# A change to a kernel

A Trainium2 kernel in raw Bass. Each change is traced through the code before it is run; then its result is given, and at the end why.

## The inputs

From the reference program:

~~~python
D_MODEL = 1024
BATCH = 1
SEQ = 512
DEPTH = 2
DEC_BATCH = 8
DEC_SEQ = 8
PAST_LEN = 256
PAGE_SIZE = 128
N_EVEN = (DEPTH + 1) // 2
N_ODD = DEPTH // 2
A_WIDTH = D_MODEL // 2
A_GROUP = 16
A_GROUPS = A_WIDTH // A_GROUP
A_STATE = 64
B_WIDTH = D_MODEL // 2
B_DK = 128
B_HEADS = B_WIDTH // B_DK
B_CHUNK = 64
D_MIX_AB = A_WIDTH + B_WIDTH
AB_COLS = A_WIDTH + 4 * B_WIDTH
C_HEADS = 8
C_HEAD_DIM = D_MODEL // C_HEADS // 2
C_VDIM = 2 * C_HEAD_DIM
C_COLS = 3 * C_HEADS * C_VDIM
Q_BLOCK = 128
REL_BUCKETS = 32
REL_MAX_DIST = 128
PEER_HEADS = 8
N_KEYS = 128
N_EXPERTS = N_KEYS * N_KEYS
PEER_TOPK = 16
PEER_QDIM = 256
PEER_BLOCK = 256
PLE_DIM = 256
EPS = 1e-6
kernel_name = 'hybrid_s5_hgrn2_diffattn_peer_step'
~~~

The reference program's inputs, by name, type and shape:

~~~text
x_prompt: float32 [1, 512, 1024]
x_sample: float32 [8, 8, 1024]
p_prompt: float32 [2, 1, 512, 256]
p_sample: float32 [2, 8, 8, 256]
state_s5_re: float32 [1, 8, 32, 64]
state_s5_im: float32 [1, 8, 32, 64]
state_hgrn: float32 [1, 8, 4, 128, 128]
cache_k: float32 [1, 20, 128, 8, 128]
cache_v: float32 [1, 20, 128, 8, 128]
page_table: int32 [8, 2]
norm_mix: float32 [2, 1024]
norm_ffn: float32 [2, 1024]
norm_ple: float32 [2, 1024]
w_in_ab: float32 [1, 1024, 2560]
w_out_ab: float32 [1, 1024, 1024]
s5_a_re: float32 [1, 32, 64]
s5_a_im: float32 [1, 32, 64]
s5_log_dt: float32 [1, 32]
s5_b_re: float32 [1, 32, 64, 16]
s5_b_im: float32 [1, 32, 64, 16]
s5_c_re: float32 [1, 32, 16, 64]
s5_c_im: float32 [1, 32, 16, 64]
s5_d: float32 [1, 512]
s5_glu_w: float32 [1, 512, 512]
s5_glu_b: float32 [1, 512]
hgrn_lower_bounds: float32 [2, 512]
hgrn_norm: float32 [1, 128]
w_in_c: float32 [1, 1024, 3072]
w_out_c: float32 [1, 1024, 1024]
c_q_norm: float32 [1, 2, 64]
c_k_norm: float32 [1, 2, 64]
c_lam_q1: float32 [1, 64]
c_lam_k1: float32 [1, 64]
c_lam_q2: float32 [1, 64]
c_lam_k2: float32 [1, 64]
c_subln: float32 [1, 128]
rel_bias: float32 [32, 8]
peer_wq: float32 [2, 1024, 2048]
peer_keys: float32 [2, 8, 2, 128, 128]
peer_u: float32 [2, 16384, 1024]
peer_v: float32 [2, 16384, 1024]
ple_proj: float32 [2, 256, 1024]
ple_gate: float32 [2, 1024, 1024]
~~~

## The kernel

This version passes the check below. Parts that the changes do not touch are left out, as marked.

~~~python
import math
from contextlib import ExitStack
import concourse.bass as bass
import concourse.mybir as mybir
import numpy as np
P = 128
D = 1024
DC = D // P
TP = 512
NB, TS = 8, 8
T = TP + NB * TS
HALF = T // 2
# ... lines 13 to 27 left out
CH = 64
NCH = TP // CH
CHD = 64
H = 8
# ... lines 32 to 35 left out
PH = 8
PK = 16
# ... lines 38 to 48 left out
class Stage:
    def __init__(self, nc, name):
        self.nc, self.name, self.sems = nc, name, []
        self.ctx = ExitStack()
    def __enter__(self):
        self.ctx.__enter__()
        return self
    def __exit__(self, *exc):
        self.ctx.__exit__(*exc)
        if exc[0] is None and self.sems:
            self.nc.clear_and_free_semaphores(self.sems)
            self.nc.all_engine_barrier()
    def sem(self, name):
        self.sems.append(self.nc.alloc_semaphore(f"{self.name}_{name}"))
        return self.sems[-1]
    def sb(self, name, shape, dt=F32):
        return self.ctx.enter_context(self.nc.sbuf_tensor(f"{self.name}_{name}", shape, dt))
    def ps(self, name, shape, dt=F32):
        return self.ctx.enter_context(self.nc.psum_tensor(f"{self.name}_{name}", shape, dt))
    def block(self):
        return self.nc.Block()
def store(eng, dr, dst, src):
    dr["n_stored"] += 1
    return eng.dma_start(dst, src).then_inc(dr["stored"], 16)
def wait_apart(eng, sem, value, column):
    eng.wait_ge(sem, value)
    eng.tensor_tensor(column, column, column, ALU.mult)
def halves(ap, n=T):
    return ap.rearrange("p (a n) -> p a n", a=2)
def at(ap, i):
    return ap[:, bass.ds(i, 1)].rearrange("p a n -> p (a n)")
def grouped(eng, count, size, body):
    for k in range(size):
        body(0, k, True)
    if count > size:
        with eng.Fori(1, count // size) as i:
            for k in range(size):
                body(i, k, False)
def paired(eng, count, body):
    grouped(eng, count, 2, body)
def looped(eng, count, body):
    body(0, True)
    with eng.Fori(1, count) as t:
# ... lines 92 to 94 left out
def take_high_act(act, high, x):
    return act.activation(high.bitcast(F32R), x, ACT.Copy)
def leave_rest(eng, rest, x, high):
    return eng.tensor_tensor(rest.bitcast(F32R), x, high, ALU.subtract)
# ... lines 99 to 101 left out
        dve.drain()
        yield leave_rest(dve, parts[:, REST, c, :], x[:, c, :], parts[:, HIGH, c, :])
def multiply_split(pe, out, weights, moving, n, start, stop):
    for m, (wp, xp) in enumerate(PRODUCTS):
        for a in range(n):
# ... lines 107 to 135 stand in the diff
            @block.vector
            def _(dve):
                def one(i, k, first):
# ... lines 139 to 144 stand in the diff
                        evacuate(dve, i * K + k - 2, k)
                grouped(dve, n_out, K, one)
                if evac_on == "dve":
                    for n in (n_out - 2, n_out - 1):
                        evacuate(dve, n, n % 2)
            @block.gpsimd
            def _(pool):
                def one(i, k, first):
                    pool.wait_ge(high_ready, i * K + k + 1)
                    leave_rest(pool, w_rest[:, k, :], w[:, k, :], w_high[:, k, :]).then_inc(rest_ready, 1)
                grouped(pool, n_out, K, one)
            @block.tensor
            def _(pe):
                def multiply(i, k, first):
                    pe.wait_ge(rest_ready, i * K + k + 1)
                    if not (first and k < 2):
                        pe.wait_ge(evacuated, i * K + k - 1)
                    for c in range(n_in):
                        if first and k == 0 and not is_split:
                            pe.wait_ge(x_ready, c + 1)
                        last = multiply_split(
                            pe, lambda a: acc[:, k % 2, a, 0:HALF],
                            lambda part: (w_high, w_rest)[part][:, k, c * P:(c + 1) * P],
                            lambda part, a: x[:, part, c, a * HALF:(a + 1) * HALF], 2, c == 0, c == n_in - 1)
                    last.then_inc(multiplied, 1)
                grouped(pe, n_out, K, multiply)
            if evac_on == "act":
# ... lines 172 to 177 stand in the diff
    return evac
def add_to(buf):
    def evac(eng, o, res):
# ... lines 181 to 187 stand in the diff
            whole = sq
        rstd = st.sb("rstd", [P, T])
        tot = st.ps("tot", [P, 2, 512])
        squared = st.sem("squared")
        summed = st.sem("summed")
# ... lines 193 to 198 stand in the diff
                    act.activation(sq[:, c, :], x[:, c, :], ACT.Square).then_inc(squared, 1)
                act.wait_ge(summed, 1)
                act.activation(halves(rstd[:]), tot[:, :, 0:HALF], ACT.Sqrt, bias=eps, scale=1.0 / D)\
                   .then_inc(rooted, 1)
            @block.tensor
            def _(pe):
                for c in range(DC):
                    pe.wait_ge(squared, c + 1)
                    for a in range(2):
                        last = pe.matmul(tot[:, a, 0:HALF], ones, sq[:, c, a * HALF:(a + 1) * HALF],
                                         start=(c == 0), stop=(c == DC - 1))
                last.then_inc(summed, 1)
            @block.vector
            def _(dve):
                dve.wait_ge(rooted, 1)
                dve.reciprocal(rstd[:], rstd[:])
                dve.drain()
                for c in range(DC):
                    dve.scalar_tensor_tensor(out=whole[:, c, :], in0=x[:, c, :], scalar=gain[:, c:c + 1],
                                             in1=rstd[:], op0=ALU.mult, op1=ALU.mult)
                    dve.drain()
                    take_high(dve, out[:, HIGH, c, :], whole[:, c, :]).then_inc(high_ready, 1)
            @block.gpsimd
            def _(pool):
# ... lines 223 to 229 stand in the diff
        collect = st.sb("collect", [P, 2 * rows])
        spread = st.sb("spread", [rows, rows * size])
        rstd = st.sb("rstd", [rows, T])
        rstd_parts = st.sb("rstd_parts", [rows, 2, T])
        tot = st.ps("tot", [rows, 2, 512])
        wide = st.ps("wide", [P, 2, 2, 512])
        masks_ready = st.sem("masks_ready")
        squared = st.sem("squared")
        summed = st.sem("summed")
        rooted = st.sem("rooted")
        inverted = st.sem("inverted")
# ... lines 241 to 246 stand in the diff
                    if c >= 2:
                        act.wait_ge(summed, c - 1)
                    act.activation(sq[:, c % 2, :], buf[:, c, :], ACT.Square).then_inc(squared, 1)
                act.wait_ge(summed, n)
                act.activation(halves(rstd[:]), tot[:, :, 0:HALF], ACT.Sqrt, bias=eps[0:rows, :], scale=1.0 / size)\
                   .then_inc(rooted, 1)
            @block.tensor
            def _(pe):
                pe.wait_ge(masks_ready, 1)
                for c in range(n):
                    pe.wait_ge(squared, c + 1)
                    for a in range(2):
                        last = pe.matmul(tot[:, a, 0:HALF], collect[:, rows - c * per:2 * rows - c * per],
# ... lines 260 to 272 left out
            def _(dve):
                dve.memset(collect[:], 0.0)
                dve.drain()
                for k in range(per):
                    dve.memset(collect[k * size:(k + 1) * size, rows + k:rows + k + 1], 1.0)
                dve.tensor_copy(spread[:].bitcast(F32R).rearrange("r (s m) -> r s m", m=size),
                                ident[0:rows, 0:rows].unsqueeze(2).to_broadcast([rows, rows, size]))
# ... lines 280 to 291 left out
def linear_by_token(nc, name, w_dram, n_cols, x, out, tile, n_tiles):
    n_half = n_cols // 512
    with Stage(nc, name) as st:
# ... lines 295 to 297 left out
        w_landed = [st.sem(f"w_landed{c}") for c in range(DC)]
        w_ready = st.sem("w_ready")
        multiplied = st.sem("multiplied")
        evacuated = st.sem("evacuated")
        rows = [min(tile, T - t * tile) for t in range(n_tiles)]
        with st.block() as block:
            @block.sync
            def _(sp):
                for c in range(DC):
                    sp.dma_start(w[:, c, :], w_dram[:, c, :]).then_inc(w_landed[c], 16)
            @block.vector
            def _(dve):
                for c in range(DC):
                    dve.wait_ge(w_landed[c], 16)
                    for last in split_on(dve, w_split[:, :, c:c + 1, :], w[:, c:c + 1, :], 1):
                        last.then_inc(w_ready, 1)
            @block.tensor
            def _(pe):
                for t, m in enumerate(rows):
# ... lines 317 to 326 left out
                    last.then_inc(multiplied, 1)
            @block.scalar
            def _(act):
                for t, m in enumerate(rows):
                    act.wait_ge(multiplied, t + 1)
                    act.activation(out[0:m, t, :].rearrange("p (a n) -> p a n", a=n_half),
                                   acc[0:m, t % 2, :, :], ACT.Copy).then_inc(evacuated, 1)
def s5(nc, dr, cst, u, cat):
    with ExitStack() as outer:
        def sb(name, shape):
            return outer.enter_context(nc.sbuf_tensor(f"s5_{name}", shape, F32))
# ... lines 338 to 343 left out
        with Stage(nc, "s5b") as st:
# ... lines 345 to 356 left out
            landed = st.sem("landed")
# ... lines 358 to 365 left out
            with st.block() as block:
                @block.sync
                def _(sp):
                    sp.dma_start(par[:], dr["s5_par"]).then_inc(landed, 16)
                    sp.dma_start(braw[:], dr["s5_b"]).then_inc(b_landed, 16)
                    sp.dma_start(ct[:], dr["s5_c"]).then_inc(c_landed, 16)
                    sp.dma_start(h0[:], dr["s5_h0"]).then_inc(landed, 16)
                    sp.wait_ge(landed, 32)
                @block.scalar
                def _(act):
                    act.wait_ge(landed, 32)
# ... lines 377 to 448 left out
                def _(pe):
                    for q in range(4):
                        pe.wait_ge(bb_ready, q + 1)
                        if q >= 2:
                            pe.wait_ge(copied, 2 * (q - 1))
                        for r in range(2):
                            for j in range(4):
                                last = pe.transpose(tr[:, q % 2, r, j, :], bb[:, r, j, :], cst["ident"])
                            last.then_inc(turned, 1)
# ... lines 458 to 501 left out
        with Stage(nc, "s5s") as st:
# ... lines 503 to 521 left out
            with st.block() as block:
# ... lines 523 to 590 left out
                def _(dve):
                    def take_y(q):
                        dve.wait_ge(h_used, 4 * q + 4)
                        res = cy[:, q % 2, :, :]
# ... lines 595 to 630 left out
                        dve.tensor_tensor(hi, hi, gi, ALU.add).then_inc(h_ready, 1)
                        dve.drain()
                        if s % 4 == 3 and s > 3:
                            take_y(s // 4 - 1)
                    take_y(3)
# ... lines 636 to 653 stand in the diff
                    dve.tensor_tensor(y, yg[:], y, ALU.mult)
def hgrn(nc, dr, cst, q, f, g, v, cat):
    NC9 = NCH + 1
    with Stage(nc, "hg") as st:
        k = st.sb("k", [P, BH, T])
# ... lines 659 to 684 left out
        def spans(buf, m):
# ... lines 686 to 690 left out
        with st.block() as block:
            @block.sync
            def _(sp):
                sp.dma_start(lbs[:], dr["hgrn_lb"]).then_inc(lb_in, 16)
                sp.wait_ge(lb_in, 16)
            @block.scalar
            def _(act):
                act.wait_ge(lb_max, 1)
                act.activation(lbs[:], lbs[:], ACT.Exp).then_inc(lb_exp, 1)
                act.activation(f[:], f[:], ACT.Sigmoid).then_inc(sig, 1)
# ... lines 701 to 709 left out
            def _(dve):
# ... lines 711 to 733 left out
                def collect(n, h):
# ... lines 735 to 738 left out
                    for c0, cn, bank in lots:
                        src = sps[:, i % 2, bank, 0:cn * CH].rearrange("p (c t) -> p c t", t=CH)
# ... lines 741 to 799 left out
        S = st.sb("S", [P, BH, P])
# ... lines 801 to 822 left out
            def _(sp):
                sp.dma_start(S0[:], dr["hgrn_s0"]).then_inc(s0_in, 16)
                sp.wait_ge(s_done, NCH)
                store(sp, dr, dr["out_hgrn_p"], S[:])
                sp.wait_ge(s_done, NCH + BH)
                store(sp, dr, dr["out_hgrn_s"], S0[:])
                sp.wait_ge(dr["stored"], 16 * dr["n_stored"])
# ... lines 830 to 936 left out
            def _(dve):
                dve.tensor_tensor(cat[:, 4:8, :], cat[:, 4:8, :], g[:], ALU.mult)
class Activities:
    def __init__(self, st, dr, layer, x, first_key, bufs, split):
        self.x, self.key0, self.bufs, self.split = x, first_key, bufs, split
        self.src = dr["peer_ut"][layer]
# ... lines 943 to 948 left out
        self.gelued = st.sem("gelued")
# ... lines 950 to 955 left out
    def load(self, sp, u, k, first):
        src = self.src[self._keys(sp, u)]
        if not first:
            if self.split:
                sp.wait_ge(self.u_split, u - self.bufs + 1)
            else:
                sp.wait_ge(self.s_ready, (u - self.bufs + 1) * UK)
        sp.dma_start(self.ut[:, k, :, :], src.rearrange("j p n -> p j n")).then_inc(self.u_in[k], 16)
    def store(self, sp, u, k):
        dst = self.dst[self._keys(sp, u)]
        sp.wait_ge(self.gelued, (u + 1) * UK)
# ... lines 967 to 974 left out
        for last in split_on(dve, self.ut_split[:, k].unsqueeze(2).rearrange("p a c j n -> p a c (j n)"),
                             self.ut[:, k].unsqueeze(1).rearrange("p c j n -> p c (j n)"), 1):
            last.then_inc(self.u_split, 1)
    def score(self, pe, u, i, k, j):
# ... lines 979 to 983 left out
        if not (isinstance(u, int) and u == 0):
            pe.wait_ge(self.gelued, u * UK + j + 1 - UK)
# ... lines 986 to 997 left out
    def gelu(self, act, u, i, k, j, first):
# ... lines 999 to 1001 left out
        act.activation(halves(self.s[:, k, j, :]), self.ps[:, j, :, 0:HALF], ACT.Gelu_apprx_tanh)\
           .then_inc(self.gelued, 1)
def peer(nc, dr, cst, layer, norm, h):
    nm = f"p{layer}"
    with ExitStack() as outer:
        xn = outer.enter_context(nc.sbuf_tensor(f"{nm}_xn", [P, 2, DC, T], F32))
        with ExitStack() as middle:
            sel = middle.enter_context(nc.sbuf_tensor(f"{nm}_sel", [P, 3, TPAD], F32))
# ... lines 1010 to 1019 stand in the diff
def select_experts(nc, dr, cst, layer, nm, q, sel, x):
    NQ = 2 * PH
    with Stage(nc, f"{nm}s") as st:
        keys = st.sb("keys", [P, NQ, P])
        qs = st.sb("qs", [P, NQ, P])
# ... lines 1025 to 1028 left out
        cand = st.sb("cand", [P, PH, PK * PK])
        work2 = work[:].rearrange("p (h c) n -> p h (c n)", c=2)
        sv = st.sb("sv", [P, PH, PK])
        pos = st.sb("pos", [P, PH, PK], U32)
        ab = st.sb("ab", [P, 2, PH, PK], U32)
        abf = st.sb("abf", [P, 2, PH, PK])
        eq = cand[:].rearrange("p h (k a) -> p h k a", a=PK)
        res = st.sb("res", [P, 3, PH, PK])
        sm = st.sb("sm", [P, PH])
        sc = st.ps("sc", [P, NQ, P])
        acts = Activities(st, dr, layer, x, 0, SEL_UNITS, False)
# ... lines 1040 to 1053 left out
        with st.block() as block:
            @block.sync
            def _(sp):
                sp.dma_start(keys[:], dr["peer_keys"][layer]).then_inc(keys_in, 16)
# ... lines 1058 to 1068 left out
            def _(pool):
                pool.memset(q[:, :, T:TPAD], 0.0).then_inc(padded, 1)
            @block.scalar
            def _(act):
                act.wait_ge(padded, 1)
                def stage(t):
                    act.activation(qs[:], q[:, :, bass.ds(t * P, P)], ACT.Copy).then_inc(staged, 1)
                def tile(t, first, last=False):
# ... lines 1077 to 1083 left out
                    act.activation(res[:, 2, :, :], sv[:], ACT.Exp).then_inc(gates_exp, 1)
                    act.wait_ge(turned, t + 1)
                    act.activation(sel[:, :, bass.ds(t * P, P)], tr, ACT.Copy).then_inc(kept, 1)
# ... lines 1087 to 1090 left out
            def _(pe):
# ... lines 1092 to 1097 left out
                def tile(t, first, last_tile=False):
# ... lines 1099 to 1106 left out
                    pe.wait_ge(acts.gelued, (t * SEL_UNITS + units(last_tile)) * UK)
# ... lines 1108 to 1182 left out
def spread_gates(nc, dr, cst, layer, nm, sel, xn):
    NQ4 = TB // 4
    DEPTH = 4
    with Stage(nc, f"{nm}g") as st:
# ... lines 1187 to 1196 left out
        multiplied = st.sem("multiplied")
        taken = st.sem("taken")
        grid_out = [st.sem(f"grid_out{k}") for k in range(2)]
        with st.block() as block:
# ... lines 1201 to 1204 left out
            def _(dve):
                def batch(i, k, first):
# ... lines 1207 to 1210 left out
                    for r in range(NQ4):
                        if not (first and k == 0 and r < DEPTH):
                            dve.wait_ge(multiplied, tb * NQ4 + r + 1 - DEPTH)
# ... lines 1214 to 1222 left out
            def _(pool):
                def batch(i, k, first):
# ... lines 1225 to 1229 left out
                    for r in range(NQ4):
                        if not (first and k == 0 and r < DEPTH):
                            wait_apart(pool, multiplied, tb * NQ4 + r + 1 - DEPTH, spare[:, r:r + 1])
# ... lines 1233 to 1238 left out
            def _(pe):
                def batch(i, k, first):
                    tb = i * 2 + k
                    for r in range(NQ4):
# ... lines 1243 to 1252 left out
                        last.then_inc(multiplied, 1)
                paired(pe, NTB, batch)
            @block.scalar
            def _(act):
                def batch(i, k, first):
                    tb = i * 2 + k
                    for r in range(NQ4):
# ... lines 1260 to 1263 left out
                        act.wait_ge(multiplied, tb * NQ4 + r + 1)
                        act.activation(grid[:, k, :, 4 * r:4 * r + 4].rearrange("p j w -> p w j"), gp[:, r % 2, :, :],
                                       ACT.Copy).then_inc(taken, 1)
# ... lines 1267 to 1290 left out
def all_experts(nc, dr, cst, layer, nm, xn, h):
    S = N_STORED
    with Stage(nc, f"{nm}e") as st:
# ... lines 1294 to 1312 left out
        gelued = st.sem("gelued")
# ... lines 1314 to 1324 left out
        with st.block() as block:
            @block.sync
            def _(sp):
                def load_gates(gs):
                    sp.dma_start(gt[:], gs.rearrange("b p n -> p b n")).then_inc(g_in, 16)
                def load(n, k, i, first, fresh):
# ... lines 1331 to 1366 left out
            def _(pe):
                def score(n, k):
                    for j in range(JB):
                        m = (n - S) * JB + j
                        pe.wait_ge(u_split, m + 1)
                        if not (isinstance(n, int) and m < 2):
                            pe.wait_ge(gelued, m - 1)
# ... lines 1374 to 1409 left out
            def _(act):
# ... lines 1411 to 1418 left out
                def gelus(n, k, last=False):
                    for j in range(JB):
# ... lines 1421 to 1423 left out
                        act.activation(halves(act_s[:, j, :]), s_ps[:, j % 2, :, 0:HALF],
                                       ACT.Gelu_apprx_tanh).then_inc(gelued, 1)
# ... lines 1426 to 1496 left out
            def _(dve):
                def gate(j):
                    return gt[:].rearrange("p b (j n) -> p j b n", j=JB)[:, j]
                def weigh(n, k, i, j, fresh):
# ... lines 1501 to 1503 left out
                    if fresh:
                        dve.wait_ge(gelued, (n - S) * JB + j + 1)
# ... lines 1506 to 1511 left out
                    dve.tensor_tensor(by_batch, by_batch, gate(j), ALU.mult).then_inc(gated, 1)
# ... lines 1513 to 1528 left out
                with dve.Fori(1, S // 2) as i:
                    step(i * 2 - 1, 1, i - 1, False)
                    step(i * 2, 0, i, False)
                step(S - 1, 1, S // 2 - 1, False)
                with dve.Fori(S // 2, NJB // 2) as i:
                    step(i * 2, 0, i, True)
                    step(i * 2 + 1, 1, i, True)
                for c in range(DC):
                    add(NJB - 1, c)
# ... lines 1538 to 1561 stand in the diff
        rep = st.sb("rep", [33, H, P])
        hot = st.sb("hot", [33, BW])
        line = st.sb("line", [P, 2, BW])
        ps = st.ps("ps", [P, 2, 2, 512])
        landed = st.sem("landed")
        spread = st.sem("spread")
        multiplied = st.sem("multiplied")
        copied = st.sem("copied")
        written = [st.sem(f"written{k}") for k in range(2)]
        with st.block() as block:
            @block.sync
            def _(sp):
                sp.dma_start(rb[:], dr["rel_bias"]).then_inc(landed, 16)
                sp.dma_start(hot[:], dr["bucket_hot"]).then_inc(landed, 16)
                for n in range(H):
                    sp.wait_ge(copied, n + 1)
                    sp.dma_start(dr["bias_rows"][n], line[:, n % 2, :]).then_inc(written[n % 2], 16)
                for k in range(2):
                    sp.wait_ge(written[k], 16 * H // 2)
            @block.vector
            def _(dve):
                dve.wait_ge(landed, 32)
                dve.tensor_copy(rep[:], rb[:].unsqueeze(2).to_broadcast([33, H, P])).then_inc(spread, 1)
            @block.tensor
            def _(pe):
                pe.wait_ge(spread, 1)
                for n in range(H):
                    if n >= 2:
                        pe.wait_ge(copied, n - 1)
                    for a in range(2):
                        last = pe.matmul(ps[:, n % 2, a, 0:BW // 2], rep[:, n, :], hot[:, a * BW // 2:(a + 1) * BW // 2],
                                         start=True, stop=True)
                    last.then_inc(multiplied, 1)
            @block.scalar
            def _(act):
                for n in range(H):
                    act.wait_ge(multiplied, n + 1)
                    if n >= 2:
                        act.wait_ge(written[n % 2], 16 * (n // 2))
                    act.activation(line[:, n % 2, :].rearrange("p (a n) -> p a n", a=2), ps[:, n % 2, :, 0:BW // 2], ACT.Copy)\
                       .then_inc(copied, 1)
def attention(nc, dr, cst, qk, v, out):
    with ExitStack() as outer:
        lam = outer.enter_context(nc.sbuf_tensor("at_lam", [P, 4], F32))
        with Stage(nc, "al") as st:
# ... lines 1607 to 1609 left out
            landed = st.sem("landed")
            summed = st.sem("summed")
            exped = st.sem("exped")
            with st.block() as block:
                @block.sync
                def _(sp):
                    sp.dma_start(lv[:], dr["c_lam"]).then_inc(landed, 16)
                    sp.wait_ge(landed, 16)
                @block.vector
                def _(dve):
                    dve.wait_ge(landed, 16)
# ... lines 1621 to 1633 left out
                def _(act):
                    act.wait_ge(summed, 1)
                    act.activation(s2[:], s2[:], ACT.Exp).then_inc(exped, 1)
        prompt_attention(nc, dr, cst, qk, v, out, lam)
        sample_attention(nc, dr, cst, qk, v, out, lam)
def prompt_attention(nc, dr, cst, qk, v, out, lam):
# ... lines 1640 to 1644 left out
    def early(m, least):
# ... lines 1646 to 1663 left out
    with Stage(nc, "pa") as st:
# ... lines 1665 to 1687 left out
        with st.block() as block:
            @block.sync
            def _(sp):
                def load(i, k, first):
                    n = i * 2 + k
                    src = dr["bias_skew"][bass.ds(n if first else sp.snap(n), 1)]
                    if not first:
                        sp.wait_ge(sc_read, (n - 1) * NQB)
                    sp.dma_start(bias[:, k, :], src.rearrange("a p n -> p (a n)")).then_inc(bias_in[k], 16)
# ... lines 1697 to 1705 left out
            def _(pool):
                def stage(i, k, first):
                    n = i * 2 + k
                    if not first:
                        pool.wait_ge(o_ready, (n - 1) * NQB)
                    pool.tensor_copy(qs[:, k, :], qk[:, bass.ds(n, 1), 0:TP].rearrange("p a n -> p (a n)"))
                    pool.tensor_copy(ks[:, k, :], qk[:, bass.ds(n + H, 1), 0:TP].rearrange("p a n -> p (a n)"))
                    pool.tensor_copy(vs[:, k, :, :], v[:, 0:NQB, bass.ds(n * P, P)]).then_inc(staged, 1)
                paired(pool, H, stage)
# ... lines 1715 to 1745 left out
                def start(n, k, qb):
                    score(n, k, qb)
                    score(*after(n, k, qb))
# ... lines 1749 to 1789 left out
            def _(act):
# ... lines 1791 to 1804 left out
                def keep_output(n, k, qb):
                    act.wait_ge(o_ready, n * NQB + qb + 1)
                    act.activation(out[:, bass.ds(n, 1), qb * P:(qb + 1) * P].rearrange("p a n -> p (a n)"),
                                   o_ps[:, qb % 2, 0:P], ACT.Copy).then_inc(o_taken, 1)
# ... lines 1809 to 1815 left out
def sample_attention(nc, dr, cst, qk, v, out, lam):
    NP = PAST // PAGE
    with Stage(nc, "sa") as st:
# ... lines 1819 to 1837 left out
        landed = st.sem("landed")
# ... lines 1839 to 1853 left out
        with st.block() as block:
            @block.sync
            def _(sp):
                sp.dma_start(pages[:], dr["pages"]).then_inc(landed, 16)
                for n in range(H):
                    for c in range(2):
                        sp.dma_start(bpast[n * 16 + c * TS:n * 16 + (c + 1) * TS, :], dr["bias_past"][n])\
                          .then_inc(landed, 16)
                sp.wait_ge(landed, 16 * (1 + 2 * H))
                sp.wait_ge(dr["stored"], 16 * dr["n_stored"])
# ... lines 1864 to 1884 left out
            def _(dve):
                dve.wait_ge(landed, 16 * (1 + 2 * H))
# ... lines 1887 to 1924 left out
            def _(act):
                def keep_keys(b):
                    for g in range(NG):
# ... lines 1928 to 1931 left out
                        act.activation(kt[:, b % 2, h0:h0 + 4, page * PAGE:(page + 1) * PAGE], k_ps[:, g % 2, :, :],
                                       ACT.Copy).then_inc(kt_ready, 1)
                keep_keys(0)
                for b in range(NB):
# ... lines 1936 to 1941 left out
                    act.activation(at_[0:NB * TS, 2, :], t_ps[0:NB * TS, 2, :], ACT.Copy).then_inc(at_ready, 1)
# ... lines 1943 to 1945 left out
                    act.activation(osb[:], o_ps[:], ACT.Copy).then_inc(o_copied, 1)
            @block.tensor
            def _(pe):
# ... lines 1949 to 1960 left out
                for b in range(NB):
# ... lines 1962 to 1977 left out
                    pe.transpose(t_ps[0:NK, 2, :], a[:, PAST:PAST + NK], cst["ident"]).then_inc(turned, 1)
# ... lines 1979 to 1990 left out
def program(nc, dr, upto=99, dumps=None):
    with ExitStack() as ctx:
        def sb(name, shape, dt=F32):
            return ctx.enter_context(nc.sbuf_tensor(name, shape, dt))
        h = sb("h", [P, DC, T])
        small = sb("small", [P, sum(CONST_COLS.values())])
        ident = sb("ident", [P, P])
        ones = sb("ones", [P, P])
# ... lines 1999 to 2001 left out
        eps = sb("eps", [P, 1])
        cst = dict(ident=ident[:], ones=ones[:], iota=iota[:], part=part[:], eps=eps[:],
# ... lines 2004 to 2012 left out
        with Stage(nc, "init") as st:
            landed = st.sem("landed")
            with st.block() as block:
                @block.sync
                def _(sp):
                    sp.dma_start(h[:], dr["xT"]).then_inc(landed, 16)
                    for dst, src in ((small, "small"), (ident, "ident"), (map_rows, "map_rows"),
                                     (iota, "iota"), (part, "part")):
                        sp.dma_start(dst[:], dr[src]).then_inc(landed, 16)
                    sp.wait_ge(landed, 6 * 16)
                @block.vector
                def _(dve):
                    dve.memset(ones[:], 1.0)
                    dve.memset(eps[:], EPS)
                    dve.wait_ge(landed, 6 * 16)
                    dve.tensor_scalar(cst["subln"], cst["subln"], 1.0 - LAM_INIT, None, ALU.mult)
# ... lines 2029 to 2036 stand in the diff
            if dumps is not None and name in dumps:
                with Stage(nc, "d" + name) as st:
                    with st.block() as block:
                        @block.sync
                        def _(sp):
                            store(sp, dr, dumps[name], buf[:])
                            sp.wait_ge(dr["stored"], 16 * dr["n_stored"])
        if upto >= 1:
            with ExitStack() as c0:
                whole = c0.enter_context(nc.sbuf_tensor("xn_whole", [P, DC, T], F32))
                cat = c0.enter_context(nc.sbuf_tensor("cat", [P, DC, T], F32))
                with ExitStack() as c1:
                    u = c1.enter_context(nc.sbuf_tensor("u", [P, 4, T], F32))
                    seg = c1.enter_context(nc.sbuf_tensor("seg_mask", [P, L5], F32))
                    cst["seg_mask"] = seg[:]
                    with Stage(nc, "seg") as st:
                        with st.block() as block:
                            @block.vector
                            def _(dve):
                                dve.memset(seg[:], 1.0)
                                dve.drain()
# ... lines 2058 to 2065 stand in the diff
                    q, f, g = [qfg[:, n * BH:(n + 1) * BH, :] for n in range(3)]
                    v = c1.enter_context(nc.sbuf_tensor("hg_v", [CH, NCH + 1, BH * P], F32))
                    chunk_mask = c1.enter_context(nc.sbuf_tensor("chunk_mask", [P, BH * T], F32))
                    level_mask = c1.enter_context(nc.sbuf_tensor("level_mask", [CH, 7, CH], F32))
                    seq_mask = c1.enter_context(nc.sbuf_tensor("seq_mask", [CH, NB], F32))
                    cst.update(chunk_mask=chunk_mask[:], level_mask=level_mask[:], seq_mask=seq_mask[:])
                    with ExitStack() as c2:
                        xn = parts(c2, "xn_hgrn")
                        with Stage(nc, "hgm") as st:
                            landed = st.sem("landed")
                            high_ready = st.sem("high_ready")
                            with st.block() as block:
                                @block.sync
                                def _(sp):
                                    sp.dma_start(level_mask[:], dr["level_mask"]).then_inc(landed, 16)
                                    sp.dma_start(seq_mask[:], dr["seq_mask"]).then_inc(landed, 16)
                                    sp.wait_ge(landed, 32)
                                @block.vector
                                def _(dve):
                                    for c in range(DC):
                                        take_high(dve, xn[:, HIGH, c, :], whole[:, c, :]).then_inc(high_ready, 1)
                                    dve.memset(chunk_mask[:], 1.0)
                                    dve.drain()
                                    m = chunk_mask[:].rearrange("p (h n) -> p h n", h=BH)
                                    for cols, n in ((slice(0, TP), CH), (slice(TP, T), TS)):
                                        starts = m[:, :, cols].rearrange("p h (c t) -> p h c t", t=n)[:, :, :, 0:1]
                                        dve.memset(starts, 0.0)
                                @block.gpsimd
                                def _(pool):
                                    for c in range(DC):
                                        pool.wait_ge(high_ready, c + 1)
                                        leave_rest(pool, xn[:, REST, c, :], whole[:, c, :], xn[:, HIGH, c, :])
                        linear(nc, "inqfg", dr["w_in_qfg"], DC, 3 * BH, xn, "act", to_buffer(qfg))
                        linear_by_token(nc, "inv", dr["w_in_i"], BH * P, xn, v, CH, NCH + 1)
                    if upto >= 2:
                        hgrn(nc, dr, cst, q, f, g, v, cat)
                if upto >= 2:
                    dump("cat", cat)
                if upto >= 3:
                    linear(nc, "outab", dr["w_out_ab"], DC, DC, cat, "dve", add_to(h), is_split=False)
        dump("h0", h)
        if upto >= 4:
            peer(nc, dr, cst, 0, norm, h)
            dump("h1", h)
        if upto >= 5:
            ple(nc, dr, cst, 0, norm, h)
            dump("h2", h)
        if upto >= 6:
            bias_lines(nc, dr, cst)
            with ExitStack() as c0:
                o = c0.enter_context(nc.sbuf_tensor("att_o", [P, H, T], F32))
                with ExitStack() as c1:
                    qk = c1.enter_context(nc.sbuf_tensor("qk", [P, 2 * H, T], F32))
# ... lines 2119 to 2135 stand in the diff
            dump("h4", h)
            ple(nc, dr, cst, 1, norm, h)
        with nc.Block() as block:
            @block.sync
            def _(sp):
                store(sp, dr, dr["out_y"], h[:])
                sp.wait_ge(dr["stored"], 16 * dr["n_stored"])
# ... lines 2143 to 2232 left out
    dr = {}
    for name, a in arrays.items():
        dr[name] = nc.dram_tensor(f"{name}_dram", a.shape, mybir.dt.from_np(a.dtype), kind="ExternalInput").ap()
    for name, shape in OUTPUTS.items():
        dr[name] = nc.dram_tensor(name, shape, F32, kind="ExternalOutput").ap()
# ... lines 2238 to 2264 left out
~~~

## The check

Each version is built for the chip and then run in the instruction-level simulator with its race detector on. The run must end, and the outputs must be finite and agree with the reference within bounds. A version can fail by a data race, a semaphore race, a deadlock, NaN or inf, wrong values, a read of memory that it has not written, or a refusal by the build. The simulator fills memory that was never written with NaN and refuses most reads of bytes that still belong to an earlier tile.

## Change 1, to the kernel above

~~~diff
--- before.py
+++ after.py
@@ -107,29 +107,50 @@
             last = pe.matmul(out(a), weights(wp).bitcast(F32R), moving(xp, a).bitcast(F32R),
                              start=start and m == 0, stop=stop and m == len(PRODUCTS) - 1)
     return last
-def linear(nc, name, w_dram, n_in, n_out, rhs, evac_on, evac, is_split=True):
+class Linear:
     K = 4
-    with Stage(nc, name) as st:
-        w = st.sb("w", [P, K, n_in * P])
-        w_high = st.sb("w_high", [P, K, n_in * P])
-        w_rest = st.sb("w_rest", [P, K, n_in * P])
+    def __init__(self, nc, name, w_dram, n_in, n_out):
+        self.w_dram, self.n_in, self.n_out = w_dram, n_in, n_out
+        self.st = Stage(nc, name)
+        self.started = False
+    def __enter__(self):
+        st, K = self.st.__enter__(), self.K
+        self.w = st.sb("w", [P, K, self.n_in * P])
+        self.w_high = st.sb("w_high", [P, K, self.n_in * P])
+        self.w_rest = st.sb("w_rest", [P, K, self.n_in * P])
+        self.w_landed = [st.sem(f"w_landed{k}") for k in range(K)]
+        self.multiplied = st.sem("multiplied")
+        return self
+    def __exit__(self, *exc):
+        self.st.__exit__(*exc)
+    def _load(self, sp, n, k):
+        src = self.w_dram[bass.ds(n, 1)]
+        if not isinstance(n, int):
+            sp.wait_ge(self.multiplied, n - self.K + 1)
+        sp.dma_start(self.w[:, k, :], src.rearrange("a p n -> p (a n)")).then_inc(self.w_landed[k], 16)
+    def start(self, sp):
+        self.started = True
+        for k in range(self.K):
+            self._load(sp, k, k)
+    def run(self, rhs, evac_on, evac, is_split=True, x_landed=None):
+        st, K, n_in, n_out = self.st, self.K, self.n_in, self.n_out
+        w, w_high, w_rest = self.w, self.w_high, self.w_rest
+        w_landed, multiplied = self.w_landed, self.multiplied
         x = rhs if is_split else st.sb("x", [P, 2, n_in, T])
         acc = st.ps("acc", [P, 2, 2, 512])
-        w_landed = [st.sem(f"w_landed{k}") for k in range(K)]
         high_ready = st.sem("high_ready")
         rest_ready = st.sem("rest_ready")
         x_ready = st.sem("x_ready")
-        multiplied = st.sem("multiplied")
         evacuated = st.sem("evacuated")
         with st.block() as block:
             @block.sync
             def _(sp):
-                def load(i, k, first):
-                    src = w_dram[bass.ds(i * K + k if first else sp.snap(i * K + k), 1)]
-                    if not first:
-                        sp.wait_ge(multiplied, i * K + k - K + 1)
-                    sp.dma_start(w[:, k, :], src.rearrange("a p n -> p (a n)")).then_inc(w_landed[k], 16)
-                grouped(sp, n_out, K, load)
+                if not self.started:
+                    self.start(sp)
+                if n_out > K:
+                    with sp.Fori(1, n_out // K) as i:
+                        for k in range(K):
+                            self._load(sp, sp.snap(i * K + k), k)
             def evacuate(eng, n, k):
                 eng.wait_ge(multiplied, n + 1)
                 evac(eng, n, acc[:, k % 2, :, 0:HALF]).then_inc(evacuated, 1)
@@ -139,6 +160,8 @@
                     dve.wait_ge(w_landed[k], i * 16 + 16)
                     take_high(dve, w_high[:, k, :], w[:, k, :]).then_inc(high_ready, 1)
                     if first and k == 0 and not is_split:
+                        if x_landed:
+                            dve.wait_ge(x_landed, 16)
                         for last in split_on(dve, x, rhs, n_in):
                             last.then_inc(x_ready, 1)
                     if evac_on == "dve" and not (first and k < 2):
@@ -172,6 +195,9 @@
                 @block.scalar
                 def _(act):
                     grouped(act, n_out, K, lambda i, k, first: evacuate(act, i * K + k, k))
+def linear(nc, name, w_dram, n_in, n_out, rhs, evac_on, evac, is_split=True):
+    with Linear(nc, name, w_dram, n_in, n_out) as lin:
+        lin.run(rhs, evac_on, evac, is_split)
 def to_buffer(buf, first=0, func=ACT.Copy):
     def evac(eng, o, res):
         return eng.activation(halves(at(buf, o + first)), res, func)
@@ -181,7 +207,7 @@
         dst = halves(at(buf, o))
         return eng.tensor_tensor(dst, dst, res, ALU.add)
     return evac
-def rmsnorm(nc, name, x, out, whole, gain, ones, eps):
+def rmsnorm(nc, name, x, out, whole, gain, ones, eps, meanwhile):
     with Stage(nc, name) as st:
         sq = st.sb("sq", [P, DC, T])
         if whole is None:
@@ -193,6 +219,10 @@
         rooted = st.sem("rooted")
         high_ready = st.sem("high_ready")
         with st.block() as block:
+            @block.sync
+            def _(sp):
+                if meanwhile:
+                    meanwhile(sp)
             @block.scalar
             def _(act):
                 for c in range(DC):
@@ -223,7 +253,7 @@
                 for c in range(DC):
                     pool.wait_ge(high_ready, c + 1)
                     leave_rest(pool, out[:, REST, c, :], whole[:, c, :], out[:, HIGH, c, :])
-def headnorm(nc, name, buf, n, per, ident, gain, eps):
+def headnorm(nc, name, buf, n, per, ident, gain, eps, meanwhile=None):
     rows, size = n * per, P // per
     with Stage(nc, name) as st:
         sq = st.sb("sq", [P, 2, T])
@@ -241,6 +271,10 @@
         widened = st.sem("widened")
         scaled = st.sem("scaled")
         with st.block() as block:
+            @block.sync
+            def _(sp):
+                if meanwhile:
+                    meanwhile(sp)
             @block.scalar
             def _(act):
                 for c in range(n):
@@ -636,18 +670,19 @@
         tables.close()
         with Stage(nc, "s5g") as st:
             yg = st.sb("yg", [P, 4, T])
-            gelued = st.sem("gelued")
+            lin = st.ctx.enter_context(Linear(nc, "glu", dr["w_glu"], 4, 4))
             with st.block() as block:
                 @block.scalar
                 def _(act):
-                    act.activation(yg[:], y, ACT.Gelu_apprx_tanh).then_inc(gelued, 1)
+                    act.activation(yg[:], y, ACT.Gelu_apprx_tanh)
                 @block.sync
                 def _(sp):
+                    lin.start(sp)
                     store(sp, dr, dr["out_s5"], ends[:])
                     sp.wait_ge(dr["stored"], 16 * dr["n_stored"])
             def gate(eng, o, res):
                 return eng.activation(halves(at(y, o)), res, ACT.Sigmoid, bias=cst["s5_glu_b"][:, bass.ds(o, 1)])
-            linear(nc, "glu", dr["w_glu"], 4, 4, yg, "act", gate, is_split=False)
+            lin.run(yg, "act", gate, is_split=False)
             with st.block() as block:
                 @block.vector
                 def _(dve):
@@ -1010,10 +1045,10 @@
             with ExitStack() as inner:
                 whole = inner.enter_context(nc.sbuf_tensor(f"{nm}_whole", [P, DC, T], F32))
                 q = inner.enter_context(nc.sbuf_tensor(f"{nm}_q", [P, 2 * PH, TPAD], F32))
-                norm(1, layer, xn, whole)
-                linear(nc, f"{nm}q", dr["w_peer_q"][layer], DC, 2 * PH, xn, "act",
-                       lambda eng, o, res: eng.activation(
-                           q[:, bass.ds(o, 1), 0:T].rearrange("p a (b n) -> p (a b) n", b=2), res, ACT.Copy))
+                with Linear(nc, f"{nm}q", dr["w_peer_q"][layer], DC, 2 * PH) as lin:
+                    norm(1, layer, xn, whole, lin.start)
+                    lin.run(xn, "act", lambda eng, o, res: eng.activation(
+                        q[:, bass.ds(o, 1), 0:T].rearrange("p a (b n) -> p (a b) n", b=2), res, ACT.Copy))
                 select_experts(nc, dr, cst, layer, nm, q, sel, whole)
             spread_gates(nc, dr, cst, layer, nm, sel, xn)
         all_experts(nc, dr, cst, layer, nm, xn, h)
@@ -1538,24 +1573,25 @@
 def ple(nc, dr, cst, layer, norm, h):
     with ExitStack() as ctx:
         xn = ctx.enter_context(nc.sbuf_tensor(f"ple{layer}_xn", [P, 2, DC, T], F32))
-        norm(2, layer, xn)
         gate = ctx.enter_context(nc.sbuf_tensor(f"ple{layer}_gate", [P, DC, T], F32))
         emb = ctx.enter_context(nc.sbuf_tensor(f"ple{layer}_emb", [P, 2, T], F32))
-        with Stage(nc, f"ple{layer}i") as st:
-            landed = st.sem("landed")
-            with st.block() as block:
-                @block.sync
-                def _(sp):
-                    sp.dma_start(emb[:], dr["pT"][layer]).then_inc(landed, 16)
-                    sp.wait_ge(landed, 16)
-        linear(nc, f"ple{layer}g", dr["w_ple_g"][layer], DC, DC, xn, "act", to_buffer(gate, func=ACT.Sigmoid))
+        early = ctx.enter_context(Stage(nc, f"ple{layer}i"))
+        landed = early.sem("landed")
+        gating = ctx.enter_context(Linear(nc, f"ple{layer}g", dr["w_ple_g"][layer], DC, DC))
+        proj = ctx.enter_context(Linear(nc, f"ple{layer}p", dr["w_ple_p"][layer], 2, DC))
+        def loads(sp):
+            gating.start(sp)
+            sp.dma_start(emb[:], dr["pT"][layer]).then_inc(landed, 16)
+            proj.start(sp)
+        norm(2, layer, xn, meanwhile=loads)
+        gating.run(xn, "act", to_buffer(gate, func=ACT.Sigmoid))
         def evac(eng, o, res):
             buf = halves(at(gate, o))
             eng.tensor_tensor(buf, buf, res, ALU.mult)
             eng.drain()
             dst = at(h, o)
             return eng.tensor_tensor(dst, dst, at(gate, o), ALU.add)
-        linear(nc, f"ple{layer}p", dr["w_ple_p"][layer], 2, DC, emb, "dve", evac, is_split=False)
+        proj.run(emb, "dve", evac, is_split=False, x_landed=landed)
 def bias_lines(nc, dr, cst):
     with Stage(nc, "bl") as st:
         rb = st.sb("rb", [33, H])
@@ -2029,8 +2065,8 @@
         def gain(kind, layer):
             n = (kind * 2 + layer) * DC
             return cst["gains"][:, n:n + DC]
-        def norm(kind, layer, out, whole=None):
-            rmsnorm(nc, f"n{kind}{layer}", h, out, whole, gain(kind, layer), cst["ones"], cst["eps"])
+        def norm(kind, layer, out, whole=None, meanwhile=None):
+            rmsnorm(nc, f"n{kind}{layer}", h, out, whole, gain(kind, layer), cst["ones"], cst["eps"], meanwhile)
         def parts(ctx, name):
             return ctx.enter_context(nc.sbuf_tensor(name, [P, 2, DC, T], F32))
         def dump(name, buf):
@@ -2058,8 +2094,9 @@
                                 dve.memset(seg[:, TP:L5].rearrange("p (b e) -> p b e", e=SEG)[:, :, 0:1], 0.0)
                     with ExitStack() as c2:
                         xn = parts(c2, "xn_s5")
-                        norm(0, 0, xn, whole)
-                        linear(nc, "inu", dr["w_in_u"], DC, 4, xn, "act", to_buffer(u))
+                        with Linear(nc, "inu", dr["w_in_u"], DC, 4) as lin:
+                            norm(0, 0, xn, whole, lin.start)
+                            lin.run(xn, "act", to_buffer(u))
                     s5(nc, dr, cst, u, cat)
                 with ExitStack() as c1:
                     qfg = c1.enter_context(nc.sbuf_tensor("hg_qfg", [P, 3 * BH, T], F32))
@@ -2119,17 +2156,18 @@
                     v = c1.enter_context(nc.sbuf_tensor("att_v", [P, NT, D], F32))
                     with ExitStack() as c2:
                         xn = parts(c2, "xn_att")
-                        norm(0, 1, xn)
-                        linear(nc, "inqk", dr["w_in_qk"], DC, 2 * H, xn, "act", to_buffer(qk))
+                        with Linear(nc, "inqk", dr["w_in_qk"], DC, 2 * H) as lin:
+                            norm(0, 1, xn, meanwhile=lin.start)
+                            lin.run(xn, "act", to_buffer(qk))
                         for a in range(2):
                             cols = slice(a * D // 2, (a + 1) * D // 2)
                             linear_by_token(nc, f"incv{a}", dr["w_in_v"][:, :, cols], D // 2, xn, v[:, :, cols], P, NT)
                     headnorm(nc, "qkn", qk, 2 * H, 2, cst["ident"],
                              lambda c: cst["qk_norm"][:, c // H:c // H + 1], cst["eps"])
                     attention(nc, dr, cst, qk, v, o)
-                headnorm(nc, "sub", o, H, 1, cst["ident"], lambda c: cst["subln"], cst["eps"])
-                dump("o", o)
-                linear(nc, "outc", dr["w_out_c"], DC, DC, o, "dve", add_to(h), is_split=False)
+                with Linear(nc, "outc", dr["w_out_c"], DC, DC) as lin:
+                    headnorm(nc, "sub", o, H, 1, cst["ident"], lambda c: cst["subln"], cst["eps"], lin.start)
+                    lin.run(o, "dve", add_to(h), is_split=False)
             dump("h3", h)
         if upto >= 7:
             peer(nc, dr, cst, 1, norm, h)
~~~

### Trace

1. The hunks in order.
 - `linear` becomes class `Linear`. `w`, `w_high`, `w_rest`, `w_landed[k]` and `multiplied` are made in `__enter__`. The first four weight DMAs move to `start`. `x`, `acc` and the other semaphores are made in `run`.
 - `run` gains `x_landed`, awaited on the vector engine before `split_on`.
 - A wrapper `linear` keeps the old signature.
 - `rmsnorm` and `headnorm` gain `meanwhile`, run on a sync block.
 - `s5g` drops semaphore `gelued`, enters a `Linear` in `st.ctx`, and starts its loads beside the gelu.
 - `peer` opens the query `Linear` around the norm.
 - `ple` opens `early`, `gating` and `proj` together. One `loads` issues their first DMAs during the norm, and the wait on `landed` moves to the vector engine.
 - `norm` forwards `meanwhile`.
 - `inu`, `inqk` and `outc` open a `Linear` around their norm, and `dump("o", o)` goes.

2. Do the weight loads keep their count? `start` calls `_load(sp, k, k)` for k = 0..3 with plain ints, so `if not isinstance(n, int)` skips the wait. `run` then does `with sp.Fori(1, n_out // K)` and passes `sp.snap(i * K + k)`.
 - n_out = 16, first trip i = 1, k = 0: tile 4 waits `multiplied >= 4 - 4 + 1 = 1`, so tile 0 in slot 0 is finished. Middle, i = 2, k = 3: tile 11 waits 8, so tile 7 is done. Last, i = 3, k = 3: tile 15 waits 12, so tile 11 is done.
 - The old value was `i * K + k - K + 1`, the same number.
 - The vector engine waits `w_landed[k] >= i * 16 + 16`. There is one DMA per slot and trip, and each slot's next load sits behind `multiplied`, so no two DMAs in flight share a semaphore. This meets the Trainium skill's DMA page warning of one semaphore per slot.
 - For n_out = 4 (`inu`, `glu`), `if n_out > K` is false and only the four started loads exist. The vector engine's `grouped` also makes one round. Counts agree.

3. Can a started flag go wrong? The wrapper never calls `start`, so `if not self.started: self.start(sp)` issues the four loads inside `run`, as before. With `start` called earlier, `run` issues only the loop. No slot is loaded twice.

4. DMA in flight across a stage's end: does the norm's `clear_and_free_semaphores(self.sems)` touch a semaphore that a weight DMA is raising? The list is per `Stage`: `squared`, `summed`, `rooted`, `high_ready` for the norm. `w_landed` and `multiplied` belong to the `Linear`'s own `Stage`, cleared only at its exit. By then the vector engine has waited every `w_landed` at its full value. Closed by `self.sems.append(...)` on separate objects.

5. Are the bytes under the early DMA free? `w` is allocated before the norm's `sq` and `rstd` and lives past them, so the two sets are disjoint while both live. Earlier owners of those bytes ended in a stage with an exit barrier. In `s5g`, `tables.close()` precedes the allocation; the freed tables were used in `s5s`, whose exit calls `all_engine_barrier()` before the loads issue. `yg` was already written from this point.

6. `s5g` without `gelued`: is `yg` read before the gelu finishes? The only printed use of `gelued` was its increment; no printed wait met it. The reader is `split_on(dve, x, rhs, n_in)` in the next block, so the end of a block must order it. Other passing code rests on that: `dve.tensor_tensor(cat[:, 4:8, :], cat[:, 4:8, :], g[:], ALU.mult)` ends the `hgg` stage with no semaphore and thus no exit barrier, though the `split_on` of `outab` reads `cat` in the next block. What the end of a block waits for is the builder's business, but the reader's ordering is unchanged by the removed increment.

7. `s5g` now has an empty `sems`, so its own exit has no barrier. `lin` sits in `st.ctx`, and its exit runs inside `self.ctx.__exit__`, clearing and issuing a barrier after the last multiplication block. `y` and `ends` are not freed before it. On sync, the loads precede `store(...)` and the wait on `dr["stored"]`; neither depends on the other.

8. `ple`: is `emb` read before it lands? The DMA is `.then_inc(landed, 16)`. The only printed reader is `split_on(dve, x, rhs, n_in)` in `proj.run`, behind `dve.wait_ge(x_landed, 16)`. PE and pool take `x` and the split weights only. One DMA raises `landed`, so 16 means it has landed. The wait stands behind `take_high` of tile 0, which needs only `w_landed[0]`, and `proj.start` was issued; no cycle. `landed` is cleared at `early`'s exit, after `proj` and `gating` have exited with barriers.

9. Nested allocation in `ple`: SBUF order is `gating` weights, `proj` weights, then `proj`'s `x`; `gating` is split and takes no `x`. PSUM order is the norm's `tot` (freed), `gating`'s `acc`, `proj`'s `acc`. Exit frees `proj` first, then `gating`: last in, first out in both memories. PSUM: each `acc` is 2·2·512·4 = 8192 bytes, 4 banks, 8 together, and the skill's PSUM page gives 8 banks of 2 KiB. It fits exactly, with no other PSUM holder printed.

10. Space, bytes per partition, T = 576. One `Linear` with n_in = 8 holds 3·16384 = 49152. The skill's SBUF page leaves about 208 KiB.
 - `ple` at the norm: h 18432, xn 36864, gate 18432, emb 4608, gating 49152, proj 12288, sq 18432, rstd 2304: 160512.
 - `peer` at the norm, taking TPAD as 640: h 18432, xn 36864, sel 7680, whole 18432, q 40960, weights 49152, sq 18432, rstd 2304: 192256.
 - `inqk` at the norm: h 18432, o 18432, qk 36864, v 5·4096 = 20480, xn 36864, weights 49152, sq 18432 (`whole = sq`), rstd 2304: 200960.
 - That leaves about 12,000 for constants: `ident` 512, `ones` 512, `eps`, `small`, `iota`, `part`, `map_rows`. The widths of the last four and lines 1999 to 2001 are left out. The gains in `small` are 48 columns (192 bytes), and the visible others are a few columns each. The fit is probable, not proved.
 - `inu`: four buffers of 18432, u 9216, the mask about 2.3 KB, xn 36864, weights 49152, rstd 2304: near 173600. Room.

11. `outc`: the weights enter, `headnorm` runs with `lin.start`, then `run` allocates `x` (36864) after the norm's frees. `o` is written by `headnorm` before `split_on` reads it in a later block. Its norm uses six PSUM banks and is released before `acc` takes four. The removed dump acts only with `dumps`.

12. Signatures: `rmsnorm` now requires `meanwhile`, and the printed caller `norm` passes it. `peer` passes `lin.start` fifth, matching `norm(kind, layer, out, whole, meanwhile)`. `headnorm` defaults to None. An empty sync function can occur (the `qkn` norm, `inu`'s `run`); it adds no instruction, so no wait changes. In `run`, `w`, `w_high`, `w_rest`, `n_in`, `n_out` and `K` are rebound as locals for the nested functions.

13. Weighing. No data path lost its wait: weight slots close on `multiplied` and `w_landed`, and `emb`, the riskiest new access because its DMA now outlives the norm and the whole gate projection, closes on `dve.wait_ge(x_landed, 16)`. The remaining doubt is SBUF during the `inqk` norm, where about 12 KB is left for constants of partly unseen size; a build refusal there is the leading failure. The forecast is a pass.

Verdict before the run: it passes the check (chance of passing: 84 in 100).

### Result

The version failed with a data race.

~~~text
RaceCondition: Single-core race (core 0)
WRITE(outab_w) without proper synchronization with prior op WRITE(outab_w) that updates outab_w_landed0 to 16, but this WRITE only waited on outab_w_landed0 >= 0 since its last clear or decrement (289 increments before that are not counted). Both are SDMA packets (numbered per (queue, engine) ring, over the whole run, in the order their producers registered them): prior is packets on HWDGE queue of SP (qSPDynamicHW) engines 0,1,2,3,4,5,6,7,8,9,10,11,12,13,14,15 (#45 on engine 0); current is packets on HWDGE queue of SP (qSPDynamicHW) engines 0,1,2,3,4,5,6,7,8,9,10,11,12,13,14,15 (#49 on engine [cut]
Prior Instruction I-4004 :  SP DMACopy out=[dt.float32@outab_w_set:[[4096, 128], [1, 1024]]] in=[dt.float32@w_out_ab_dram_set:[[1024, 128], [1, 1024]]] queue=qSPDynamicHW mode=Copy oob_is_err=True cce_op=AluOpType.bypass single_packet=False ant_dge_precooked=True  update:S[outab_w_landed0]+=16
Current Instruction I-4013 :  SP DMACopy out=[dt.float32@outab_w_set:[[4096, 128], [1, 1024]]] in=[dt.float32@w_out_ab_dram_set+524288:[[1024, 128], [1, 1024]]] queue=qSPDynamicHW mode=Copy oob_is_err=True cce_op=AluOpType.bypass single_packet=False ant_dge_precooked=True  update:S[outab_w_landed0]+=16
~~~

## Trying a fix

The message puts two SP writes of `outab_w` in conflict: packet #45 raises `outab_w_landed0`, and #49 reads `w_out_ab_dram_set+524288`. That offset is 4·128·1024 elements, tile 4, which reuses slot 0. The text after "engine 0" is cut. With n_out = 8 and K = 4, `sp.Fori(1, n_out // K)` has the single trip i = 1. The constant offset and missing order show that `sp.snap(i * K + k)` most likely arrives as the int 4. The change's `if not isinstance(n, int)` then skips `multiplied >= 1`, which the old `if not first` kept. A repair must exempt only tiles 0 to 3. Doing so in `_load` also mends `outc` and both `ple` products, with 8 tiles each. The printed `isinstance` tests in `score` already carry a bound.

~~~diff
--- before.py
+++ after.py
@@ -126,5 +126,5 @@
     def _load(self, sp, n, k):
         src = self.w_dram[bass.ds(n, 1)]
-        if not isinstance(n, int):
+        if not (isinstance(n, int) and n < self.K):
             sp.wait_ge(self.multiplied, n - self.K + 1)
         sp.dma_start(self.w[:, k, :], src.rearrange("a p n -> p (a n)")).then_inc(self.w_landed[k], 16)
~~~

Tile 4 now waits for `multiplied >= 1`, and tiles 5 to 7 for 2 to 4, whether the index is an int or a register value. The first four loads still wait for nothing, so no deadlock arises in `start`. No memory or semaphore is added. The remaining risk is later code that the race hid, above all `ple`, where `gating` and `proj` interleave their semaphores and the `emb` load stays in flight across the norm. A pass is likely. Chance of passing: 88 in 100.

The patched version passed the check.

The pass bears out that the index of tile 4 was an int: the patch changes the guard's outcome only for an int of at least `self.K`. It cures the fault by restoring the `multiplied` wait, and gives up neither the early loads nor their overlap with the norm. `outc` and both `ple` products are mended through the same line. No printed place needs a further mend. The patched version was not run on a chip.

## Why change 1 failed

The rule is that a load into a slot already in use must come after the slot's previous load has landed and after the last read of its bytes, here by `take_high` and `leave_rest`. The wait on `multiplied` gives both, since PE multiplies a tile only after `rest_ready`. It also keeps the next tile's `take_high` and `leave_rest` from overwriting `w_high` and `w_rest` while PE reads them. Before the change, `if not first` supplied it for every load inside the loop, whatever the type of the index.

A chip could be harmed too: by the Trainium skill's DMA page, the writes of two DMAs through one queue are not ordered, and sharing a semaphore lets a wait pass early, so `take_high` could read mixed tiles. Tile 4 could also land over tile 0 before tile 0 is read.

The trace in hindsight. Step 2 went wrong. It tested "n_out = 16" and "n_out = 4" and closed with "Counts agree", without running n_out = 8, the value of `outab`, `gating`, `proj` and `outc`. It also took for granted that what `sp.snap` returns is never an `int`, which is exactly what the new test relies on. The removed lines showed the danger: the old guard was a flag fixed by the caller, and the change replaced it with a type test.

Step 13's "No data path lost its wait" falls with it. So does step 2's "no two DMAs in flight share a semaphore", since the loads of tiles 0 and 4 of `outab` share one with no wait between them. Step 8's "PE and pool take `x` and the split weights only" is also wrong for pool, whose `leave_rest` reads the raw `w` and does not read `x`; its conclusion about `emb` stands. The space doubt of step 10 did not materialise: the patched version was built and passed.

To carry over. When a change replaces a caller-set `first` flag by a test of the index's Python type, check every trip count of the loop, a single trip included, because the index may then be a constant and the slot-reuse wait vanish.
